# A change to a kernel

A Trainium2 kernel in Tile for eight cores. Each change is traced through the code before it is run; then its result is given, and at the end why.

## The inputs

From the reference program:

~~~python
D_MODEL = 1024
BATCH = 1
SEQ = 1024
DEPTH = 1
CHUNK = 64
POOL_WIDTH = D_MODEL // 2
POOL_WINDOWS = (2, 4, 8, 16)
N_POOL_GROUPS = len(POOL_WINDOWS)
POOL_GROUP = POOL_WIDTH // N_POOL_GROUPS
ATTN_WIDTH = D_MODEL - POOL_WIDTH
HEAD_DIM = 64
N_HEADS = ATTN_WIDTH // HEAD_DIM
Q_BLOCK = 128
IN_WIDTH = POOL_WIDTH + 3 * ATTN_WIDTH + N_HEADS
N_EXPERTS = 32
TOP_K = 4
D_EXPERT = D_MODEL
SWIGLU_LIMIT = 7.0
SWIGLU_ALPHA = 1.702
EXPERT_BLOCK = 128
RMS_EPS = 1e-5
kernel_name = 'hybrid_pool_fox_moe_block'
_drawn_inputs = setup_float32
def setup_float32(seed: int = 0) -> dict:
    key = jax.random.key(0)
    ks = jax.random.split(key, 16)
    f32 = jnp.float32
    L = DEPTH
    def nrm(k, shape, scale):
        return jax.random.normal(k, shape, f32) * scale
    return {
        'x': nrm(ks[0], (BATCH, SEQ, D_MODEL), 1.0),
        'g_mix': 1.0 + nrm(ks[1], (L, D_MODEL), 0.05),
        'w_in': nrm(ks[2], (L, D_MODEL, IN_WIDTH), D_MODEL ** -0.5),
        'b_forget': 2.0 + nrm(ks[3], (L, N_HEADS), 0.5),
        'w_pool': nrm(ks[4], (L, N_POOL_GROUPS, POOL_GROUP, POOL_GROUP), POOL_GROUP ** -0.5),
        'pool_scale': 1.0 + nrm(ks[5], (L, POOL_WIDTH), 0.1),
        'w_out': nrm(ks[6], (L, D_MODEL, D_MODEL), D_MODEL ** -0.5),
        'g_ffn': 1.0 + nrm(ks[7], (L, D_MODEL), 0.05),
        'w_router': nrm(ks[8], (L, D_MODEL, N_EXPERTS), D_MODEL ** -0.5),
        'b_router': nrm(ks[9], (L, N_EXPERTS), 0.01),
        'w_up': nrm(ks[10], (L, N_EXPERTS, D_MODEL, 2 * D_EXPERT), D_MODEL ** -0.5),
        'b_up': nrm(ks[11], (L, N_EXPERTS, 2 * D_EXPERT), 0.01),
        'w_down': nrm(ks[12], (L, N_EXPERTS, D_EXPERT, D_MODEL), D_EXPERT ** -0.5),
        'b_down': nrm(ks[13], (L, N_EXPERTS, D_MODEL), 0.01),
        'g_final': 1.0 + nrm(ks[14], (D_MODEL,), 0.05),
    }
def setup_float32(seed=0):
    import zlib
    import numpy as np
    out = dict(_drawn_inputs(seed))
    spreads = {}
    factors = {'b_up': 8.0, 'b_down': 8.0}
    for name, (base, spread) in spreads.items():
        noise = np.random.default_rng([zlib.crc32(name.encode()), seed]).standard_normal(out[name].shape)
        drawn = base * np.exp(spread * noise) if base else spread * noise
        out[name] = __import__('jax').numpy.asarray(drawn.astype(out[name].dtype))
    for name, factor in factors.items():
        out[name] = (out[name] * factor).astype(out[name].dtype)
    return out
def setup_inputs():
    return {k: jnp.asarray(v).astype(jnp.bfloat16) for k, v in setup_float32(0).items()}
~~~

## The kernel

This version passes the check below. Parts that the changes do not touch are left out, as marked.

~~~python
import numpy as np
import concourse.bass as bass
import concourse.tile as tile
from concourse import mybir
from concourse.kernels.custom_comms.mesh import tile_mesh_allgather_device, tile_mesh_alltoall_device
BF = mybir.dt.bfloat16
F32 = mybir.dt.float32
I32 = mybir.dt.int32
ALU = mybir.AluOpType
ACT = mybir.ActivationFunctionType
AX = mybir.AxisListType
P = 128
D = 1024
NT = 8
NK = 8
CAP = 176
RA = 96
RB = 32
NB = RB // 16
B1 = CAP - P
GROUPS = [list(range(8))]
ALL = ("core_a", "core_b", "hbm")
def input_shard_spec():
    return {
        "w_up": (None, ALL, None, None),
        "w_down": (None, ALL, None, None),
        "b_up": (None, ALL, None),
    }
def band_tables():
    out = np.zeros((4, P, 3, P), np.float32)
    i = np.arange(P)
    for g, w in enumerate((2, 4, 8, 16)):
        d = i[None, :] - i[:, None]
        inside = (d >= 0) & (d < w)
        cnt = np.minimum(i + 1, w).astype(np.float32)
        out[g, :, 0] = inside / cnt[None, :] - np.eye(P)
        out[g, :, 1] = inside / float(w) - np.eye(P)
        d = d + P
        out[g, :, 2] = ((d >= 0) & (d < w)) / float(w)
    return out
def kernel(tc, ins, outs):
    nc = tc.nc
    V, S, G, T, SP = nc.vector, nc.scalar, nc.gpsimd, nc.tensor, nc.sync
    out = outs[0]
    x = ins["x"]
    w_in = ins["w_in"]
    h2all = nc.dram_tensor("h2all", [1024, D], BF)
    ybufA = nc.dram_tensor("ybufA", [8 * RA, D], BF)
    ybufB = nc.dram_tensor("ybufB", [8 * RB, D], BF)
    band = nc.inline_tensor(band_tables(), name="band")
    def after(later, earlier, why):
        tc.add_manual_dep(later.ins, earlier.ins.name, mybir.DependencyInfo(mybir.DependencyClass.Sync, mybir.DependencyReason.DATA), reason=why)
    pid = SP.partition_id()
    pida = S.partition_id()
    pidg = G.partition_id()
    pidv = V.partition_id()
    with (
        tc.sbuf_pool(name="const", bufs=1) as cp,
        tc.sbuf_pool(name="wring", bufs=24) as wp,
        tc.sbuf_pool(name="keep", bufs=1) as kp,
        tc.psum_pool(name="ps", bufs=8) as pp,
    ):
        def bank(dt=F32):
            return pp.tile([P, 512], F32, name="b") if dt is F32 else pp.tile([P, 1024], BF, name="b")
        order = {mybir.EngineType.PE, mybir.EngineType.DVE, mybir.EngineType.Activation}
        side = []
        def fill(n=1):
            for _ in range(n):
                if side:
                    side.pop(0)()
        x_own = kp.tile([P, D], BF, name="x_own")
        yrp = kp.tile([P, 8, 64], BF, name="yrp")
        yra = kp.tile([P, 8, 64], BF, name="yra")
        wor = kp.tile([P, 8, 64], BF, name="wor")
        x1 = kp.tile([P, D], F32, name="x1")
        h2 = kp.tile([P, D], BF, name="h2")
        gates = kp.tile([P, 32], F32, name="gates")
        mown = kp.tile([P, 32], BF, name="mown")
        mall = kp.tile([P, 8, 32], BF, name="mall")
        gfin = kp.tile([P, D], BF, name="gfin")
        buc = kp.tile([P, 4, 16], F32, name="buc")
        ysa = kp.tile([P, 8, 64], BF, name="ysa")
        ysp = kp.tile([P, 8, 64], BF, name="ysp")
        worh = kp.tile([P, 64], BF, name="worh")
        warm = cp.tile([P, 512], BF, name="warm")
        V.memset(warm[:], 0.0)
        ident = cp.tile([P, P], BF, name="ident")
        V.memset(ident[:], 1.0)
        G.affine_select(out=ident[:], in_=ident[:], pattern=[[-1, P]], compare_op=ALU.is_equal, fill=0.0, base=0, channel_multiplier=1)
        mhalf = cp.tile([P, 1], F32, name="mhalf")
        G.memset(mhalf[:], -0.5)
        maskS = cp.tile([P, P], BF, name="maskS")
        maskT = cp.tile([P, P], BF, name="maskT")
        triF = cp.tile([P, P], F32, name="triF")
        triB = cp.tile([P, P], BF, name="triB")
        onesF = cp.tile([P, P], F32, name="onesF")
        onesB = cp.tile([P, P], BF, name="onesB")
        iota1 = cp.tile([P, CAP], F32, name="iota1")
        iota1b = cp.tile([P, CAP], BF, name="iota1b")
        iota0b = cp.tile([P, P], BF, name="iota0b")
        iotap = cp.tile([P, 1], F32, name="iotap")
        fl3 = cp.tile([P, 8, 4], F32, name="fl3")
        fl8 = cp.tile([P, 4, 8], F32, name="fl8")
        tv = cp.tile([P, 4, 8, 4], BF, name="tv")
        with (
            tc.sbuf_pool(name="own", bufs=1) as op,
        ):
            wo = op.tile([P, 8, 1024], BF, name="wo")
            gf = op.tile([P, D], BF, name="gf")
            wr = op.tile([P, NK, 32], BF, name="wr")
            br = op.tile([P, 32], BF, name="br")
            gr = op.tile([P, NK, 64], BF, name="gr")
            with (
                tc.sbuf_pool(name="front", bufs=1) as fp,
                tc.sbuf_pool(name="fx", bufs=8) as xp,
                tc.sbuf_pool(name="fy", bufs=2) as yp,
            ):
                wall = fp.tile([P, NK, 257], BF, name="wall")
                wsrc = w_in[0].rearrange("(k p) c -> p k c", p=P)
                wu = fp.tile([P, NK, P], BF, name="wu")
# ... lines 121 to 123 left out
                S.dma_start(out=wall[:, :, 128:192], in_=wsrc[:, :, bass.ds(1536 + pida * 64, 64)])
                S.dma_start(out=wall[:, :, 192:193], in_=wsrc[:, :, bass.ds(2048 + pida, 1)])
                xts = []
                rows = fp.tile([P, P], BF, name="rows")
                for t in range(NT):
                    xt = xp.tile([P, D], BF, name="xt")
                    SP.dma_start(out=xt[:], in_=x[0, t * P : (t + 1) * P, :])
                    if t == 0:
                        SP.dma_start(out=rows[0:8, :], in_=ins["g_mix"][0].rearrange("(k p) -> k p", p=P))
                        SP.dma_start(out=rows[8:16, :], in_=ins["g_ffn"][0].rearrange("(k p) -> k p", p=P))
                        SP.dma_start(out=rows[16:80, :], in_=ins["b_up"][0].rearrange("e (f p) -> (e f) p", p=P))
                    xts.append(xt)
                wpool = fp.tile([P, 64], BF, name="wpool")
                G.dma_start(out=wpool[:], in_=ins["w_pool"][0, bass.ds(pidg // 2, 1), :, bass.ds((pidg % 2) * 64, 64)].rearrange("o c d -> (o c) d"))
                bf_t = fp.tile([P, 1], BF, name="bf_t")
                G.dma_start(out=bf_t[:], in_=ins["b_forget"][0:1, bass.ds(pidg, 1)].partition_broadcast(P))
                bandt = fp.tile([P, 3, P], BF, name="bandt")
                G.dma_start(out=bandt[:], in_=band[bass.ds(pidg // 2, 1), :, :, :].rearrange("o p a b -> p (o a) b"))
                wo_own = fp.tile([P, D], BF, name="wo_own")
                SP.dma_start(out=wo_own[:], in_=ins["w_out"][0, bass.ds(pid * P, P), :])
                SP.dma_start(out=wr[:], in_=ins["w_router"][0].rearrange("(k p) e -> p k e", p=P))
                SP.dma_start(out=x_own[:], in_=x[0, bass.ds(pid * P, P), :])
                psc = fp.tile([P, 64], BF, name="psc")
                SP.dma_start(out=psc[:], in_=ins["pool_scale"][0:1, bass.ds(pid * 64, 64)].partition_broadcast(P))
                for h in range(2):
                    SP.dma_start(out=wo[:, 4 * h : 4 * h + 4, :], in_=ins["w_out"][0].rearrange("(k p) d -> p k d", p=P)[:, 4 * h : 4 * h + 4, :])
                SP.dma_start(out=gf[:], in_=ins["g_ffn"][0:1, :].partition_broadcast(P))
                SP.dma_start(out=br[:], in_=ins["b_router"][0:1, :].partition_broadcast(P))
                zero = kp.tile([P, D], BF, name="zero")
                V.memset(zero[:], 0.0)
                wup_t, wdn_t, wdma = [], [], []
                def load_expert(e):
                    ups, dns = [], []
                    for j in range(8):
                        w = wp.tile([P, 2048], BF, name="w")
                        wdma.append(SP.dma_start(out=w[:], in_=ins["w_up"][0, e, j * P : (j + 1) * P, :]))
                        ups.append(w)
                    for j in range(4):
                        w = wp.tile([P, 2, 1024], BF, name="w")
                        wdma.append(SP.dma_start(out=w[:], in_=ins["w_down"][0, e].rearrange("(k p) c -> p k c", p=P)[:, 2 * j : 2 * j + 2, :]))
                        dns.append(w)
                    wup_t.append(ups)
                    wdn_t.append(dns)
                load_expert(0)
                for j in range(2, 12):
                    after(wdma[j], wdma[j - 2], "pace")
                SP.dma_start(out=gfin[:], in_=ins["g_final"][:].unsqueeze(0).partition_broadcast(P))
                sums = fp.tile([P, NT], F32, name="sums")
                rstd = fp.tile([P, NT], F32, name="rstd")
                xT = fp.tile([P, NT, NK, P], BF, name="xT")
                vau = fp.tile([P, NT, 65], BF, name="vau")
                G.memset(vau[:, :, 64:65], 1.0)
                zh = fp.tile([P, NT, 64], BF, name="zh")
                zl = fp.tile([P, NT, 64], BF, name="zl")
                z = fp.tile([P, NT], F32, name="z")
                qa = fp.tile([68, 1024], BF, name="qa")
                ka = fp.tile([68, 1024], BF, name="ka")
                V.memset(qa[64:68, :], 1.0)
                az = fp.tile([P, NT], F32, name="az")
                ez = fp.tile([P, NT], F32, name="ez")
                lz = fp.tile([P, NT], F32, name="lz")
                lf = fp.tile([P, NT], F32, name="lf")
                le = fp.tile([P, NT + 1], F32, name="le")
                G.memset(le[:, 0:1], 0.0)
                c4 = fp.tile([P, NT, 4], BF, name="c4")
                G.memset(c4[:], 1.0)
                n4 = fp.tile([P, NT, 4], BF, name="n4")
                G.memset(n4[:], 1.0)
                r0 = fp.tile([P, NT], F32, name="r0")
                r1 = fp.tile([P, NT], F32, name="r1")
                mx = fp.tile([P, NT, 2], F32, name="mx")
                ri = fp.tile([P, NT], F32, name="ri")
                gcol = fp.tile([P, 16], F32, name="gcol")
                wuT = fp.tile([P, NK * P], BF, name="wuT")
                bff = fp.tile([P, 1], F32, name="bff")
                grf = fp.tile([P, NK, 32], F32, name="grf")
                pvs, pqs, qks, pts = {}, {}, {}, {}
                def sq(t):
                    junk = fp.tile([P, D], BF, name="junk")
                    S.activation(junk[:], xts[t][:], ACT.Square, accum_out=sums[:, t : t + 1])
                    G.tensor_scalar(sums[:, t : t + 1], sums[:, t : t + 1], 1.0 / D, 1e-5, ALU.mult, ALU.add)
                    G.tensor_tensor(rstd[:, t : t + 1], sums[:, t : t + 1], mhalf[:], ALU.pow)
                def tr(t):
                    ps = bank(BF)
                    for k in range(NK):
                        T.transpose(ps[:, k * P : (k + 1) * P], xts[t][:, k * P : (k + 1) * P], ident[:])
                    V.tensor_copy(xT[:, t, :, :].rearrange("p k c -> p (k c)"), ps[:])
                def proj(t):
                    pv = bank()
                    for k in range(NK):
                        T.matmul(pv[:, 0:257], xT[:, t, k, :], wall[:, k, :], start=(k == 0), stop=(k == NK - 1))
                    rt = rstd[:, t : t + 1]
                    qk = yp.tile([P, P], BF, name="qk")
                    S.activation(qk[:], pv[:, 0:P], ACT.Copy, scale=rt)
                    qks[t] = qk
                    V.tensor_scalar(z[:, t : t + 1], pv[:, 192:193], rt, bff[:, 0:1], ALU.mult, ALU.add)
                    V.tensor_scalar(vau[:, t, 0:64], pv[:, 128:192], rt, None, ALU.mult)
                    V.tensor_scalar(zh[:, t, :], pv[:, 193:257], rt, None, ALU.mult)
                    V.scalar_tensor_tensor(zl[:, t, :], pv[:, 193:257], rt, zh[:, t, :], ALU.mult, ALU.subtract)
                def qkt(t):
                    pq = bank(BF)
                    T.transpose(pq[:, 0:P], qks[t][:], ident[:])
                    S.activation(qa[0:64, t * P : (t + 1) * P], pq[0:64, 0:P], ACT.Copy, scale=0.125)
                    S.copy(ka[0:64, t * P : (t + 1) * P], pq[64:128, 0:P])
                def decay1(h):
                    s = slice(h * 4, h * 4 + 4)
                    S.activation(az[:, s], z[:, s], ACT.Abs)
                    S.activation(ez[:, s], az[:, s], ACT.Exp, scale=-1.0)
                    S.activation(lz[:, s], ez[:, s], ACT.Ln, bias=1.0)
                def decay2(h):
                    a, b = h * 4, h * 4 + 4
                    s = slice(a, b)
                    V.scalar_tensor_tensor(lf[:, s], z[:, s], 0.0, lz[:, s], ALU.min, ALU.subtract)
                    V.tensor_tensor_scan(le[:, a + 1 : b + 1], onesF[:, 0:4], lf[:, s], le[:, a : a + 1], ALU.mult, ALU.add)
                def decay3(h):
                    a, b = h * 4, h * 4 + 4
                    s = slice(a, b)
                    pc = bank()
                    T.matmul(pc[:, 0:4], triF[:], lf[:, s], start=True, stop=False)
                    T.matmul(pc[:, 0:4], onesF[:], le[:, s], start=False, stop=True)
                    V.tensor_scalar(c4[:, s, 0], pc[:, 0:4], -1.0, None, ALU.mult)
                    V.scalar_tensor_tensor(r0[:, s], pc[:, 0:4], -1.0, c4[:, s, 0], ALU.mult, ALU.subtract)
                    V.tensor_copy(c4[:, s, 1], r0[:, s])
                    V.tensor_tensor(r1[:, s], r0[:, s], c4[:, s, 1], ALU.subtract)
                    V.tensor_copy(c4[:, s, 2], r1[:, s])
                def decay4(h):
                    a, b = h * 4, h * 4 + 4
                    pk = bank()
                    for t in range(a, b):
                        T.matmul(pk[64:68, (t - a) * P : (t - a + 1) * P], c4[:, t, :], ident[:], start=True, stop=True)
                    V.tensor_copy(ka[64:68, a * P : b * P], pk[64:68, :])
                def att_s(i):
                    w = (i + 1) * P
                    qs = slice(i * P, w)
                    for c, a in enumerate(range(0, w, 512)):
                        b = min(a + 512, w)
                        ps = bank()
                        T.matmul(ps[:, 0 : b - a], qa[0:67, qs], ka[0:67, a:b], start=True, stop=(b != w))
                        if b == w:
                            T.matmul(ps[:, i * P - a : w - a], ident[:], maskS[:], start=False, stop=True)
                        if i < 4:
                            V.tensor_reduce(n4[:, i, 3:4], ps[:, 0 : b - a], axis=AX.X, op=ALU.max, negate=True)
                        else:
                            V.tensor_reduce(mx[:, i, c : c + 1], ps[:, 0 : b - a], axis=AX.X, op=ALU.max)
                    if i >= 4:
                        V.tensor_reduce(n4[:, i, 3:4], mx[:, i, :], axis=AX.X, op=ALU.max, negate=True)
                def att_n(i):
                    pn = bank()
                    T.matmul(pn[64:68, 0:P], n4[:, i, :], ident[:], start=True, stop=True)
                    V.tensor_copy(qa[64:68, i * P : (i + 1) * P], pn[64:68, 0:P])
                def att_e(i):
                    w = (i + 1) * P
                    qs = slice(i * P, w)
                    pT = yp.tile([P, 1024], BF, name="pT")
                    for a in range(0, i + 1, 4):
                        b = min(a + 4, i + 1)
                        ps2 = bank()
                        for kt in range(a, b):
                            T.matmul(ps2[:, (kt - a) * P : (kt - a + 1) * P], ka[0:68, kt * P : (kt + 1) * P], qa[0:68, qs], start=True, stop=(kt < i))
                        if b == i + 1:
                            T.matmul(ps2[:, (i - a) * P : (i - a + 1) * P], ident[:], maskT[:], start=False, stop=True)
                        S.activation(pT[:, a * P : b * P], ps2[:, 0 : (b - a) * P], ACT.Exp)
                    pts[i] = pT
                def att_v(i):
                    py = bank()
                    for kt in range(i + 1):
                        T.matmul(py[:, 0:65], pts[i][:, kt * P : (kt + 1) * P], vau[:, kt, :], start=(kt == 0), stop=(kt == i))
                    V.reciprocal(ri[:, i : i + 1], py[:, 64:65])
                    V.tensor_scalar(ysa[:, i, :], py[:, 0:64], ri[:, i : i + 1], None, ALU.mult)
                def pool():
                    ppl = bank()
                    for t in range(NT):
                        o = ppl[:, t * 64 : (t + 1) * 64]
                        cur = bandt[:, 0 if t == 0 else 1, :]
                        T.matmul(o, cur, zh[:, t, :], start=True, stop=False)
                        T.matmul(o, cur, zl[:, t, :], start=False, stop=(t == 0))
                        if t:
                            T.matmul(o, bandt[:, 2, :], zh[:, t - 1, :], start=False, stop=False)
                            T.matmul(o, bandt[:, 2, :], zl[:, t - 1, :], start=False, stop=True)
                    V.tensor_tensor(ysp[:], ppl[:].rearrange("p (t c) -> p t c", t=8), psc[:].unsqueeze(1).to_broadcast([P, 8, 64]), ALU.mult)
                yTs = {}
                scr = op.tile([P, 1], F32, name="scr")
                def foldT(src, base):
                    ps = bank(BF)
                    for c in range(4):
                        T.transpose(ps[:, c * P : (c + 1) * P], src[:].rearrange("p r c -> p (r c)")[:, c * P : (c + 1) * P], ident[:])
                    yTs[base] = yT = op.tile([P, 512], BF, name="yT%d" % base)
                    V.tensor_copy(yT[:, 0:256], ps[:, 0:256])
                    S.copy(yT[:, 256:512], ps[:, 256:512])
                def foldX(base, start, stop):
                    for hh in range(2):
                        for c in range(4):
                            T.matmul(pxs[hh][:], yTs[base][:, c * P : (c + 1) * P], wo[:, base + c, hh * 512 : (hh + 1) * 512], start=(start and c == 0), stop=(stop and c == 3))
                def foldL(base, stop):
                    for c in range(4):
                        T.matmul(plg[:, 0:64], yTs[base][:, c * P : (c + 1) * P], wor[:, base + c, :], start=False, stop=(stop and c == 3))
                with tc.manual_schedule(engines=order):
# ... lines 321 to 326 left out
                    def hot(n, w=512):
                        for _ in range(n):
                            T.matmul(pwm[:, 0:w], warm[:, 0:P], warm[:, 0:w], start=True, stop=True)
# ... lines 330 to 359 left out
                    proj(1)
                    sq(4)
                    tr(4)
                    qkt(1)
                    proj(2)
                    sq(5)
                    tr(5)
                    qkt(2)
                    proj(3)
                    decay1(0)
                    sq(6)
                    tr(6)
                    qkt(3)
                    proj(4)
                    decay2(0)
                    sq(7)
                    tr(7)
                    qkt(4)
                    decay3(0)
                    proj(5)
                    decay4(0)
                    qkt(5)
                    proj(6)
                    att_s(0)
                    att_s(1)
                    qkt(6)
                    proj(7)
                    decay1(1)
                    att_n(0)
                    att_s(2)
                    qkt(7)
                    att_n(1)
                    att_s(3)
                    decay2(1)
                    att_e(0)
                    att_n(2)
                    att_e(1)
                    decay3(1)
                    att_n(3)
                    pool()
                    tile_mesh_alltoall_device(tc, yrp[:], ysp[:], replica_groups=GROUPS, stream="p")
                    G.memset(triB[:], 1.0)
                    G.affine_select(out=triB[:], in_=triB[:], pattern=[[1, P]], compare_op=ALU.is_gt, fill=0.0, base=0, channel_multiplier=-1)
                    G.memset(onesB[:], 1.0)
                    G.iota(iota1[:], pattern=[[1, CAP]], base=1, channel_multiplier=0, allow_small_or_imprecise_dtypes=True)
                    G.tensor_copy(iota1b[:], iota1[:])
                    G.tensor_scalar(iota0b[:], iota1[:, 0:P], -1.0, None, ALU.add)
                    G.iota(iotap[:], pattern=[[0, 1]], base=0, channel_multiplier=1, allow_small_or_imprecise_dtypes=True)
                    G.memset(fl3[:], 1.0)
                    G.memset(fl3[:, :, 0:1], 0.0)
                    G.memset(fl3[:, :, 3:4], 0.0)
                    G.memset(fl8[:], 1.0)
                    G.memset(fl8[:, :, 0:1], 0.0)
                    G.memset(tv[:, :, :, 3:4], 1.0)
                    for t in range(8):
                        G.memset(tv[:, :, t, 0:1], float(t * P))
                    G.tensor_copy(tv[:, :, :, 1:2].rearrange("p e t o -> p (e t o)"), iotap[:].to_broadcast([P, 32]))
                    att_e(2)
                    decay4(1)
                    att_v(0)
                    att_e(3)
                    att_v(1)
                    att_s(4)
                    att_s(5)
                    att_n(4)
                    att_v(2)
                    att_s(6)
                    att_n(5)
                    att_e(4)
                    att_v(3)
                    V.tensor_tensor(grf[:], wr[:], gcol[:, 8:16].unsqueeze(2).to_broadcast([P, NK, 32]), ALU.mult)
                    S.copy(gr[:, :, 0:32], grf[:])
                    V.tensor_tensor(gr[:, :, 32:64], grf[:], gr[:, :, 0:32], ALU.subtract)
# ... lines 433 to 435 left out
                    woT = fp.tile([P, D], BF, name="junk")
# ... lines 437 to 445 left out
                    wf = fp.tile([P, 64], F32, name="wf")
# ... lines 447 to 456 left out
                    xoT = op.tile([P, D], BF, name="xoT")
# ... lines 458 to 469 left out
            with tc.manual_schedule(engines=order):
# ... lines 471 to 477 left out
                ss = op.tile([P, 2], F32, name="ss")
                jk = op.tile([P, D], BF, name="jk")
# ... lines 480 to 483 left out
                lg = op.tile([P, 32], F32, name="lg")
                lg0 = op.tile([P, 32], F32, name="lg0")
                V.tensor_copy(lg0[:], plg[:, 0:32])
                V.tensor_tensor(lg[:], plg[:, 32:64], lg0[:], ALU.add)
                s1 = op.tile([P, 1], F32, name="s1")
                V.tensor_scalar(s1[:], ss[:, 0:1], 1.0 / D, 1e-5, ALU.mult, ALU.add)
                V.scalar_tensor_tensor(s1[:], ss[:, 1:2], 1.0 / D, s1[:], ALU.mult, ALU.add)
                rs = op.tile([P, 1], F32, name="rs")
                G.tensor_tensor(rs[:], s1[:], mhalf[:], ALU.pow)
                V.scalar_tensor_tensor(lg[:], lg[:], rs[:, 0:1], br[:], ALU.mult, ALU.add)
                m8 = op.tile([P, 8], F32, name="m8")
# ... lines 495 to 501 left out
                nm = op.tile([P, 1], F32, name="nm")
                V.tensor_scalar(nm[:], m8[:, 0:1], -1.0, None, ALU.mult)
                eg = op.tile([P, 32], F32, name="eg")
                S.activation(eg[:], lg[:], ACT.Exp, bias=nm[:, 0:1])
                gs = op.tile([P, 1], F32, name="gs")
# ... lines 507 to 509 left out
        with (
            tc.sbuf_pool(name="moe", bufs=1, reuse_waits="tile") as mp,
            tc.sbuf_pool(name="moe2", bufs=2, reuse_waits="tile") as m2,
            tc.sbuf_pool(name="moex", bufs=4, reuse_waits="tile") as m4,
            tc.sbuf_pool(name="moe3", bufs=3, reuse_waits="tile") as m3,
        ):
            bd = mp.tile([32, D], BF, name="bd")
            SP.dma_start(out=bd[:], in_=ins["b_down"][0])
            mo = mp.tile([P, 4, 8], BF, name="mo")
            rkcn = mp.tile([P, 2, 4, 8], F32, name="rkcn")
            rk, cn = rkcn[:, 0], rkcn[:, 1]
            cnT = mp.tile([P, 8, 4], F32, name="cnT")
            ic = mp.tile([P, 4, 8], F32, name="ic")
            pos = mp.tile([P, 4, 8], F32, name="pos")
            ir = mp.tile([P, 8, 4], F32, name="ir")
            rw = mp.tile([P, 4, 8], F32, name="rw")
            big = mp.tile([P, 4, 8], F32, name="big")
            b16 = mp.tile([P, 8], F32, name="b16")
            sf_, si_, xs_, xT_ = {}, {}, {}, {}
            def route():
                V.tensor_copy(mo[:], mall[:, :, bass.ds(pidv * 4, 4)].rearrange("p t e -> p e t"))
                pr = bank()
                mof = mo[:].rearrange("p e t -> p (e t)")
                T.matmul(pr[:, 0:32], triB[:], mof, start=True, stop=True)
                T.matmul(pr[:, 32:64], onesB[:], mof, start=True, stop=True)
                V.tensor_copy(rkcn[:].rearrange("p a e t -> p (a e t)"), pr[:, 0:64])
                V.tensor_tensor_scan(ic[:].rearrange("p e t -> p (e t)"), fl8[:].rearrange("p e t -> p (e t)"), cn.rearrange("p e t -> p (e t)"), 0.0, ALU.mult, ALU.add)
                V.tensor_tensor(pos[:], ic[:], cn, ALU.subtract)
                V.tensor_tensor(pos[:], pos[:], rk, ALU.add)
                V.scalar_tensor_tensor(pos[:], pos[:], 1.0, mo[:], ALU.add, ALU.mult)
            def route2():
                V.tensor_copy(cnT[:], cn.rearrange("p e t -> p t e"))
                V.tensor_tensor_scan(ir[:].rearrange("p t e -> p (t e)"), fl3[:].rearrange("p t e -> p (t e)"), cnT[:].rearrange("p t e -> p (t e)"), 0.0, ALU.mult, ALU.add)
                V.tensor_tensor(ir[:], ir[:], cnT[:], ALU.subtract)
                V.tensor_tensor(rw[:], ir[:].rearrange("p t e -> p e t"), rk, ALU.add)
                V.tensor_scalar(big[:, 0:3, :], rw[:, 0:3, :], float(RA), 8192.0, ALU.is_ge, ALU.mult)
                V.tensor_scalar(big[:, 3, :], rw[:, 3, :], float(RB), 8192.0, ALU.is_ge, ALU.mult)
                V.tensor_scalar(b16[:], rw[:, 3, :], 16.0, 112.0, ALU.is_ge, ALU.mult)
                V.tensor_tensor(rw[:, 3, :], rw[:, 3, :], b16[:], ALU.add)
                V.tensor_tensor(tv[:, :, :, 2], rw[:], big[:], ALU.max)
            ohs = {}
            def hot(n):
                for _ in range(n):
                    T.matmul(pwm[:], warm[:, 0:P], warm[:], start=True, stop=True)
            def onehot(e):
                ohs[e] = (mp if e == 0 else m2).tile([P, 8, CAP], BF, name="oh")
                for t in range(8):
                    V.tensor_scalar(ohs[e][:, t, :], iota1b[:], pos[:, e, t : t + 1], None, ALU.is_equal)
            def count_in(e, pi, a, b):
                sf = sf_[e]
                for blk, n in ((0, P), (1, B1)):
                    o = blk * 4
                    for t in range(8):
                        T.matmul(pi[0:n, o + a : o + b], ohs[e][:, t, blk * P : blk * P + n], tv[:, e, t, a:b], start=(t == 0), stop=(t == 7))
                V.tensor_copy(sf[:, a:b], pi[:, a:b])
                V.tensor_copy(sf[0:B1, 4 + a : 4 + b], pi[0:B1, 4 + a : 4 + b])
            def index(e, w):
                sf_[e] = sf = m4.tile([P, 8], F32, name="sf")
                gi = m4.tile([P, 2], I32, name="gi")
                xs = m4.tile([P, 2, D], BF, name="xs")
                count_in(e, bank(), 0, w)
                V.tensor_tensor(gi[:, 0:1], sf[:, 0:1], sf[:, 1:2], ALU.add)
                V.tensor_tensor(gi[0:B1, 1:2], sf[0:B1, 4:5], sf[0:B1, 5:6], ALU.add)
                gd = []
                for b, n in ((0, P), (1, B1)):
                    gd.append(G.indirect_dma_start(out=xs[0:n, b, :], out_offset=None, in_=h2all[:, :], in_offset=bass.IndirectOffsetOnAxis(ap=gi[0:n, b : b + 1], axis=0)))
                xs_[e] = xs
                return gd
            def slots(e):
                sf = sf_[e]
                si = m4.tile([P, 2], I32, name="si")
                if e == 0:
                    count_in(0, bank(), 2, 4)
                for b, n in ((0, P), (1, B1)):
                    o = b * 4
                    V.tensor_scalar(sf[0:n, o : o + 1], sf[0:n, o : o + 1], (RA if e < 3 else 16) / 128.0, None, ALU.mult)
                    V.tensor_tensor(sf[0:n, o + 2 : o + 3], sf[0:n, o : o + 1], sf[0:n, o + 2 : o + 3], ALU.add)
                    V.tensor_scalar(sf[0:n, o + 3 : o + 4], sf[0:n, o + 3 : o + 4], -8192.0, 8192.0, ALU.mult, ALU.add)
                    V.tensor_tensor(si[0:n, b : b + 1], sf[0:n, o + 2 : o + 3], sf[0:n, o + 3 : o + 4], ALU.add)
                si_[e] = si
            def xpose(e):
                xTe = m2.tile([P, NK, CAP], BF, name="xTe")
                for b, n in ((0, P), (1, B1)):
                    ps = bank(BF)
                    for k in range(NK):
                        T.transpose(ps[:, k * P : k * P + n], xs_[e][0:n, b, k * P : (k + 1) * P], ident[0:n, 0:n])
                    V.tensor_copy(xTe[:, :, b * P : b * P + n], ps[:].rearrange("p (k c) -> p k c", k=NK)[:, :, 0:n])
                xT_[e] = xTe
            ats = {}
            def up(e):
                at = m2.tile([P, NK, CAP], BF, name="at")
                prev = None
                for f in range(8):
                    pg = bank()
                    for hh in range(2):
                        for k in range(NK):
                            T.matmul(pg[:, hh * 256 : hh * 256 + CAP], wup_t[e][k][:, hh * 1024 + f * P : hh * 1024 + (f + 1) * P], xT_[e][:, k, :], start=(k == 0), stop=(k == NK - 1))
                    gg = m3.tile([P, CAP], BF, name="gg")
                    V.tensor_scalar(gg[:], pg[:, 0:CAP], buc[:, e, f : f + 1], 7.0, ALU.add, ALU.min)
                    ll = m3.tile([P, CAP], BF, name="ll")
                    V.tensor_scalar(ll[:], pg[:, 256 : 256 + CAP], buc[:, e, 8 + f : 9 + f], 8.0, ALU.add, ALU.min)
                    sg = m3.tile([P, CAP], BF, name="sg")
                    S.activation(sg[:], gg[:], ACT.Silu, scale=1.702)
                    if prev:
                        V.scalar_tensor_tensor(at[:, f - 1, :], prev[0][:], -6.0, prev[1][:], ALU.max, ALU.mult)
                    prev = (ll, sg)
                    fill()
                V.scalar_tensor_tensor(at[:, 7, :], prev[0][:], -6.0, prev[1][:], ALU.max, ALU.mult)
                ats[e] = at
            def scatter(e, b, n, ye):
                yb = ybufA if e < 3 else ybufB
                lim = 8 * (RA if e < 3 else RB) - 1
                G.indirect_dma_start(out=yb[:, :], out_offset=bass.IndirectOffsetOnAxis(ap=si_[e][0:n, b : b + 1], axis=0), in_=ye[0:n, :], in_offset=None, bounds_check=lim, oob_is_err=False)
            def down(e):
                at = ats[e]
                pd = bank()
                for dt in range(8):
                    for f in range(8):
                        T.matmul(pd[:, dt * B1 : (dt + 1) * B1], wdn_t[e][f // 2][:, f % 2, dt * P : (dt + 1) * P], at[:, f, P:CAP], start=(f == 0), stop=(f == 7))
                yt = m2.tile([P, 8 * B1], BF, name="yt")
                S.activation(yt[:], pd[:, 0 : 8 * B1], ACT.Copy, scale=1.0 / 1.702)
                ye0 = m2.tile([P, D], BF, name="ye0")
                for hh in range(2):
                    py = bank()
                    for f in range(8):
                        T.matmul(py[:], at[:, f, 0:P], wdn_t[e][f // 2][:, f % 2, hh * 512 : (hh + 1) * 512], start=(f == 0), stop=(f == 7))
                    if hh == 0:
                        ps = bank(BF)
                        for k in range(NK):
                            T.transpose(ps[0:B1, k * P : (k + 1) * P], yt[:, k * B1 : (k + 1) * B1], ident[:])
                        S.activation(ye0[:, 0:512], py[:], ACT.Copy, scale=1.0 / 1.702)
                        ye1 = m2.tile([P, D], BF, name="ye1")
                        S.copy(ye1[0:B1, 0:512], ps[0:B1, 0:512])
                        V.tensor_copy(ye1[0:B1, 512:1024], ps[0:B1, 512:1024])
                        scatter(e, 1, B1, ye1)
                    else:
                        S.activation(ye0[:, 512:768], py[:, 0:256], ACT.Copy, scale=1.0 / 1.702)
                        V.tensor_scalar(ye0[:, 768:1024], py[:, 256:512], 1.0 / 1.702, None, ALU.mult)
                        scatter(e, 0, P, ye0)
            rco = mp.tile([P, 64], F32, name="rco")
            iro = mp.tile([P, 32], F32, name="iro")
            smA = mp.tile([RA, 8, P], BF, name="smA")
            smB = mp.tile([P, NB, P], BF, name="smB")
            amB = mp.tile([P, NB, 8, 16], BF, name="amB")
            gb = mp.tile([P, 32], BF, name="gb")
            gT = mp.tile([32, P], BF, name="gT")
            def own_rank():
                po = bank()
                T.matmul(po[:, 0:32], triB[:], mown[:], start=True, stop=True)
                T.matmul(po[:, 32:64], onesB[:], mown[:], start=True, stop=True)
                V.tensor_copy(rco[:], po[:, 0:64])
                V.tensor_tensor_scan(iro[:], fl3[:].rearrange("p t e -> p (t e)"), rco[:, 32:64], 0.0, ALU.mult, ALU.add)
                V.tensor_tensor(iro[:], iro[:], rco[:, 32:64], ALU.subtract)
                V.tensor_tensor(iro[:], iro[:], rco[:, 0:32], ALU.add)
                V.tensor_copy(gb[:], gates[:])
            ams = {}
            def comb1(c):
                am = m2.tile([P, 3, RA], BF, name="am")
                for j in range(3):
                    q = c * 4 + j
                    G.tensor_scalar(am[:, j, :], iota0b[:, 0:RA], iro[:, q : q + 1], gates[:, q : q + 1], ALU.is_equal, ALU.mult)
                q = c * 4 + 3
                G.tensor_scalar(amB[:, :, c, :], iota0b[:, 0:RB].rearrange("p (b i) -> p b i", b=NB), iro[:, q : q + 1], gates[:, q : q + 1], ALU.is_equal, ALU.mult)
                ams[c] = am
            def comb2(c):
                pcm = bank()
                for j in range(3):
                    T.matmul(pcm[0:RA, 0:P], ams[c][:, j, :], ident[:], start=(j == 0), stop=(j == 2))
                S.copy(smA[:, c, :], pcm[0:RA, 0:P])
            def combB():
                pcb = bank()
                for b in range(NB):
                    T.matmul(pcb[:, b * P : (b + 1) * P], amB[:, b].rearrange("p c i -> p (c i)"), ident[:], start=True, stop=True)
                S.copy(smB[:].rearrange("p b t -> p (b t)"), pcb[:, 0 : NB * P])
                ptg = bank(BF)
                T.transpose(ptg[0:32, 0:P], gb[:], ident[:])
                V.tensor_copy(gT[:], ptg[0:32, 0:P])
            gat = mp.tile([P, 8, D], BF, name="gat")
            yrB = mp.tile([P, NB, D], BF, name="yrB")
            with tc.manual_schedule(engines=order):
# ... lines 690 to 708 left out
                for e in range(2, 4):
                    load_expert(e)
                for j in range(15, len(wdma)):
                    after(wdma[j], gd[1], "weights after the gather") if j < 17 else after(wdma[j], wdma[j - 2], "pace")
                xpose(0)
                slots(0)
                side += [own_rank, lambda: slots(1), lambda: comb1(0), lambda: comb1(1), lambda: slots(2), lambda: slots(3)]
                up(0)
                xpose(1)
                down(0)
                for c in range(8):
                    side.append(lambda c=c: (comb2(c), comb1(c + 2) if c < 6 else None))
                side.append(combB)
                up(1)
                xpose(2)
# ... lines 724 to 731 left out
                down(3)
                for hh in range(2):
                    sl = slice(hh * 512, (hh + 1) * 512)
                    T.matmul(pfs[hh][:], gT[:], bd[:, sl], start=True, stop=False)
                    for c in range(8):
                        T.matmul(pfs[hh][:], smA[:, c, :], gat[0:RA, c, sl], start=False, stop=False)
                for b in range(NB):
                    tile_mesh_alltoall_device(tc, yrB[:, b, :], ybufB[b * P : (b + 1) * P, :], "R (S p) f -> S (R p) f", replica_groups=GROUPS, stream="yb%d" % b)
                x2 = mp.tile([P, D], F32, name="x2")
                s2 = mp.tile([P, 2], F32, name="s2")
                for hh in range(2):
                    sl = slice(hh * 512, (hh + 1) * 512)
                    for b in range(NB):
                        T.matmul(pfs[hh][:], smB[:, b, :], yrB[:, b, sl], start=False, stop=(b == NB - 1))
                    V.tensor_tensor(x2[:, sl], pfs[hh][:], x1[:, sl], ALU.add)
                    j2 = m2.tile([P, 512], BF, name="j2")
                    S.activation(j2[:], x2[:, sl], ACT.Square, accum_out=s2[:, hh : hh + 1])
                s3 = mp.tile([P, 1], F32, name="s3")
                V.tensor_scalar(s3[:], s2[:, 0:1], 1.0 / D, 1e-5, ALU.mult, ALU.add)
                V.scalar_tensor_tensor(s3[:], s2[:, 1:2], 1.0 / D, s3[:], ALU.mult, ALU.add)
                r2 = mp.tile([P, 1], F32, name="r2")
                G.tensor_tensor(r2[:], s3[:], mhalf[:], ALU.pow)
                fin = mp.tile([P, D], BF, name="fin")
# ... lines 755 to 761 left out
~~~

## The check

Each version is built for the chip and then run in the instruction-level simulator with its race detector on. The run must end, and the outputs must be finite and agree with the reference within bounds. A version can fail by a data race, a semaphore race, a deadlock, NaN or inf, wrong values, a read of memory that it has not written, or a refusal by the build. The simulator fills memory that was never written with NaN and refuses most reads of bytes that still belong to an earlier tile. Tile gives a tile its slot at its first write; tiles of one tag take their slots in the order in which the code first writes them, while other ready work may be reordered; a deadlock over slots is found when the kernel is built.

## Change 1, to the kernel above

~~~diff
--- before.py
+++ after.py
@@ -19,13 +19,8 @@
 NB = RB // 16
 B1 = CAP - P
 GROUPS = [list(range(8))]
-ALL = ("core_a", "core_b", "hbm")
 def input_shard_spec():
-    return {
-        "w_up": (None, ALL, None, None),
-        "w_down": (None, ALL, None, None),
-        "b_up": (None, ALL, None),
-    }
+    return {}
 def band_tables():
     out = np.zeros((4, P, 3, P), np.float32)
     i = np.arange(P)
@@ -48,6 +43,7 @@
     ybufA = nc.dram_tensor("ybufA", [8 * RA, D], BF)
     ybufB = nc.dram_tensor("ybufB", [8 * RB, D], BF)
     band = nc.inline_tensor(band_tables(), name="band")
+    before = nc.inline_tensor(np.tril(np.ones((8, 8), np.float32), -1), name="before")
     def after(later, earlier, why):
         tc.add_manual_dep(later.ins, earlier.ins.name, mybir.DependencyInfo(mybir.DependencyClass.Sync, mybir.DependencyReason.DATA), reason=why)
     pid = SP.partition_id()
@@ -102,6 +98,8 @@
         fl3 = cp.tile([P, 8, 4], F32, name="fl3")
         fl8 = cp.tile([P, 4, 8], F32, name="fl8")
         tv = cp.tile([P, 4, 8, 4], BF, name="tv")
+        bmask = cp.tile([P, 8], F32, name="bmask")
+        limit = cp.tile([P, 8, 4], F32, name="limit")
         with (
             tc.sbuf_pool(name="own", bufs=1) as op,
         ):
@@ -131,7 +129,7 @@
                     if t == 0:
                         SP.dma_start(out=rows[0:8, :], in_=ins["g_mix"][0].rearrange("(k p) -> k p", p=P))
                         SP.dma_start(out=rows[8:16, :], in_=ins["g_ffn"][0].rearrange("(k p) -> k p", p=P))
-                        SP.dma_start(out=rows[16:80, :], in_=ins["b_up"][0].rearrange("e (f p) -> (e f) p", p=P))
+                        SP.dma_start(out=rows[16:80, :], in_=ins["b_up"][0, bass.ds(pid * 4, 4), :].rearrange("e (f p) -> (e f) p", p=P))
                     xts.append(xt)
                 wpool = fp.tile([P, 64], BF, name="wpool")
                 G.dma_start(out=wpool[:], in_=ins["w_pool"][0, bass.ds(pidg // 2, 1), :, bass.ds((pidg % 2) * 64, 64)].rearrange("o c d -> (o c) d"))
@@ -139,6 +137,7 @@
                 G.dma_start(out=bf_t[:], in_=ins["b_forget"][0:1, bass.ds(pidg, 1)].partition_broadcast(P))
                 bandt = fp.tile([P, 3, P], BF, name="bandt")
                 G.dma_start(out=bandt[:], in_=band[bass.ds(pidg // 2, 1), :, :, :].rearrange("o p a b -> p (o a) b"))
+                G.dma_start(out=bmask[:], in_=before[bass.ds(pidg, 1), :].partition_broadcast(P))
                 wo_own = fp.tile([P, D], BF, name="wo_own")
                 SP.dma_start(out=wo_own[:], in_=ins["w_out"][0, bass.ds(pid * P, P), :])
                 SP.dma_start(out=wr[:], in_=ins["w_router"][0].rearrange("(k p) e -> p k e", p=P))
@@ -156,11 +155,11 @@
                     ups, dns = [], []
                     for j in range(8):
                         w = wp.tile([P, 2048], BF, name="w")
-                        wdma.append(SP.dma_start(out=w[:], in_=ins["w_up"][0, e, j * P : (j + 1) * P, :]))
+                        wdma.append(SP.dma_start(out=w[:], in_=ins["w_up"][0, bass.ds(pid * 4 + e, 1), j * P : (j + 1) * P, :].rearrange("o p c -> p (o c)")))
                         ups.append(w)
                     for j in range(4):
                         w = wp.tile([P, 2, 1024], BF, name="w")
-                        wdma.append(SP.dma_start(out=w[:], in_=ins["w_down"][0, e].rearrange("(k p) c -> p k c", p=P)[:, 2 * j : 2 * j + 2, :]))
+                        wdma.append(SP.dma_start(out=w[:], in_=ins["w_down"][0, bass.ds(pid * 4 + e, 1), 2 * j * P : (2 * j + 2) * P, :].rearrange("o (k p) c -> p (o k) c", p=P)))
                         dns.append(w)
                     wup_t.append(ups)
                     wdn_t.append(dns)
@@ -366,36 +365,31 @@
                     tr(5)
                     qkt(2)
                     proj(3)
-                    decay1(0)
                     sq(6)
                     tr(6)
                     qkt(3)
+                    sq(7)
                     proj(4)
-                    decay2(0)
-                    sq(7)
+                    decay1(0)
                     tr(7)
                     qkt(4)
+                    decay2(0)
+                    proj(5)
                     decay3(0)
-                    proj(5)
-                    decay4(0)
                     qkt(5)
                     proj(6)
+                    decay4(0)
+                    qkt(6)
+                    proj(7)
                     att_s(0)
                     att_s(1)
-                    qkt(6)
-                    proj(7)
-                    decay1(1)
+                    qkt(7)
                     att_n(0)
                     att_s(2)
-                    qkt(7)
                     att_n(1)
+                    decay1(1)
                     att_s(3)
-                    decay2(1)
-                    att_e(0)
                     att_n(2)
-                    att_e(1)
-                    decay3(1)
-                    att_n(3)
                     pool()
                     tile_mesh_alltoall_device(tc, yrp[:], ysp[:], replica_groups=GROUPS, stream="p")
                     G.memset(triB[:], 1.0)
@@ -408,18 +402,25 @@
                     G.memset(fl3[:], 1.0)
                     G.memset(fl3[:, :, 0:1], 0.0)
                     G.memset(fl3[:, :, 3:4], 0.0)
+                    G.memset(limit[:, :, 0:3], float(RA))
+                    G.memset(limit[:, :, 3:4], float(RB))
                     G.memset(fl8[:], 1.0)
                     G.memset(fl8[:, :, 0:1], 0.0)
                     G.memset(tv[:, :, :, 3:4], 1.0)
                     for t in range(8):
                         G.memset(tv[:, :, t, 0:1], float(t * P))
                     G.tensor_copy(tv[:, :, :, 1:2].rearrange("p e t o -> p (e t o)"), iotap[:].to_broadcast([P, 32]))
+                    decay2(1)
+                    att_n(3)
+                    decay3(1)
+                    att_e(0)
+                    att_e(1)
                     att_e(2)
                     decay4(1)
+                    att_e(3)
                     att_v(0)
-                    att_e(3)
+                    att_s(4)
                     att_v(1)
-                    att_s(4)
                     att_s(5)
                     att_n(4)
                     att_v(2)
@@ -662,6 +663,75 @@
                 V.tensor_tensor(iro[:], iro[:], rco[:, 32:64], ALU.subtract)
                 V.tensor_tensor(iro[:], iro[:], rco[:, 0:32], ALU.add)
                 V.tensor_copy(gb[:], gates[:])
+            gpre = mp.tile([P, 32], F32, name="gpre")
+            ov = mp.tile([P, 32], F32, name="ov")
+            ovb = mp.tile([P, 32], BF, name="ovb")
+            gover = mp.tile([P, 32], F32, name="gover")
+            nover = mp.tile([P, 33], I32, name="nover")
+            novf = mp.tile([P, 1], F32, name="novf")
+            gtm = mp.tile([P, 32, 8], F32, name="gtm")
+            def overflow1():
+                pc = bank()
+                T.matmul(pc[:, 0:256], onesB[:], mall[:].rearrange("p r e -> p (r e)"), start=True, stop=True)
+                V.tensor_tensor(gtm[:], pc[:, 0:256].rearrange("p (r e) -> p e r", r=8), bmask[:].unsqueeze(1).to_broadcast([P, 32, 8]), ALU.mult)
+                V.tensor_reduce(gpre[:], gtm[:], axis=AX.X, op=ALU.add)
+                V.tensor_tensor(gpre[:], gpre[:], rco[:, 0:32], ALU.add)
+            def overflow2():
+                V.tensor_tensor(ov[:], iro[:], limit[:].rearrange("p t e -> p (t e)"), ALU.is_ge)
+                V.scalar_tensor_tensor(ov[:], gpre[:], float(CAP), ov[:], ALU.is_ge, ALU.max)
+                V.tensor_tensor(ovb[:], ov[:], mown[:], ALU.mult)
+                V.scalar_tensor_tensor(gover[:], ovb[:], 1.0 / 1.702, gates[:], ALU.mult, ALU.mult)
+                po = bank()
+                T.matmul(po[:, 0:32], onesB[:], ovb[:], start=True, stop=True)
+                V.tensor_copy(nover[:, 0:32], po[:, 0:32])
+                V.tensor_reduce(novf[:], po[:, 0:32], axis=AX.X, op=ALU.add)
+                V.tensor_copy(nover[:, 32:33], novf[:])
+            def own_expert(fb, spare, hT, e):
+                bu = fb.tile([16, P], BF, name="bu")
+                SP.dma_start(out=bu[:], in_=ins["b_up"][0, bass.ds(e, 1), :].rearrange("o (f p) -> (o f) p", p=P))
+                pb = bank(BF)
+                T.transpose(pb[:, 0:16], bu[:], ident[0:16, 0:16])
+                bc = fb.tile([P, 16], F32, name="bc")
+                V.tensor_copy(bc[:], pb[:, 0:16])
+                V.tensor_scalar(bc[:, 8:16], bc[:, 8:16], 1.0, None, ALU.add)
+                py = [bank(), bank()]
+                for f in range(8):
+                    wf_ = spare[1][:].rearrange("p (k h c) -> p k h c", k=NK, h=2)
+                    for hh in range(2):
+                        SP.dma_start(out=wf_[:, :, hh, :], in_=ins["w_up"][0, bass.ds(e, 1), :, hh * 1024 + f * P : hh * 1024 + (f + 1) * P].rearrange("o (k p) c -> p (o k) c", p=P))
+                    wd_ = spare[2][:, 0:1024]
+                    SP.dma_start(out=wd_, in_=ins["w_down"][0, bass.ds(e, 1), f * P : (f + 1) * P, :].rearrange("o p c -> p (o c)"))
+                    pg = bank()
+                    for hh in range(2):
+                        for k in range(NK):
+                            T.matmul(pg[:, hh * P : (hh + 1) * P], wf_[:, k, hh, :], hT[:, k, :], start=(k == 0), stop=(k == NK - 1))
+                    gg = fb.tile([P, P], BF, name="gg")
+                    V.tensor_scalar(gg[:], pg[:, 0:P], bc[:, f : f + 1], 7.0, ALU.add, ALU.min)
+                    ll = fb.tile([P, P], BF, name="ll")
+                    V.tensor_scalar(ll[:], pg[:, P : 2 * P], bc[:, 8 + f : 9 + f], 8.0, ALU.add, ALU.min)
+                    sg = fb.tile([P, P], BF, name="sg")
+                    S.activation(sg[:], gg[:], ACT.Silu, scale=1.702)
+                    at = fb.tile([P, P], BF, name="at")
+                    V.scalar_tensor_tensor(at[:], ll[:], -6.0, sg[:], ALU.max, ALU.mult)
+                    for hh in range(2):
+                        T.matmul(py[hh][:], at[:], wd_[:, hh * 512 : (hh + 1) * 512], start=(f == 0), stop=(f == 7))
+                gcol_ = fb.tile([P, 1], F32, name="gc")
+                V.tensor_copy(gcol_[:], gover[:, bass.ds(e, 1)])
+                for hh in range(2):
+                    sl = slice(hh * 512, (hh + 1) * 512)
+                    V.scalar_tensor_tensor(x1[:, sl], py[hh][:], gcol_[:, 0:1], x1[:, sl], ALU.mult, ALU.add)
+            def own_overflow():
+                some = nc.values_load(nover[0:1, 32:33], min_val=0, max_val=4096)
+                spare = [wp.tile([P, 2048], BF, name="w") for _ in range(3)]
+                with tc.If(some > 0):
+                    with tc.sbuf_pool(name="fb", bufs=1, reuse_waits="tile") as fb:
+                        hT = spare[0][:, 0:1024].rearrange("p (k c) -> p k c", k=NK)
+                        ph = bank(BF)
+                        for k in range(NK):
+                            T.transpose(ph[:, k * P : (k + 1) * P], h2[:, k * P : (k + 1) * P], ident[:])
+                        V.tensor_copy(spare[0][:, 0:1024], ph[:])
+                        with tc.For_i(0, 32, 1) as e:
+                            own_expert(fb, spare, hT, e)
             ams = {}
             def comb1(c):
                 am = m2.tile([P, 3, RA], BF, name="am")
@@ -712,7 +782,7 @@
                     after(wdma[j], gd[1], "weights after the gather") if j < 17 else after(wdma[j], wdma[j - 2], "pace")
                 xpose(0)
                 slots(0)
-                side += [own_rank, lambda: slots(1), lambda: comb1(0), lambda: comb1(1), lambda: slots(2), lambda: slots(3)]
+                side += [own_rank, overflow1, lambda: slots(1), overflow2, lambda: comb1(0), lambda: comb1(1), lambda: slots(2), lambda: slots(3)]
                 up(0)
                 xpose(1)
                 down(0)
@@ -737,6 +807,7 @@
                         T.matmul(pfs[hh][:], smA[:, c, :], gat[0:RA, c, sl], start=False, stop=False)
                 for b in range(NB):
                     tile_mesh_alltoall_device(tc, yrB[:, b, :], ybufB[b * P : (b + 1) * P, :], "R (S p) f -> S (R p) f", replica_groups=GROUPS, stream="yb%d" % b)
+                own_overflow()
                 x2 = mp.tile([P, D], F32, name="x2")
                 s2 = mp.tile([P, 2], F32, name="s2")
                 for hh in range(2):
~~~

### Trace

1. The diff, in order.
- `input_shard_spec` returns `{}`, so `w_up`, `w_down` and `b_up` arrive whole, like `x`.
- New inline DRAM tensor `before`, [8, 8].
- New const tiles `bmask` [P, 8] and `limit` [P, 8, 4].
- `rows[16:80]` and the `load_expert` sources are indexed by `pid * 4`.
- A Pool DMA fills `bmask`.
- Attention and decay steps are reordered; `limit` gets Pool memsets.
- New moe tiles; new `overflow1`, `overflow2`, `own_expert` and `own_overflow`, the last taking three tiles of tag `w`.
- `side` grows from 6 to 8 entries; `own_overflow()` comes before `x2`.

2. Weights. Do cores still see their own four experts? `route` takes `mall[:, :, bass.ds(pidv * 4, 4)]`, so core c owns experts 4c to 4c+3, and `pid * 4 + e` gives 0..3 on core 0, 12..15 on core 3 and 28..31 on core 7. All lie inside 32. `w_up` slice [1, 128, 2048] becomes [128, 2048]. `w_down` rows `2*j*P : (2*j+2)*P` become [128, 2, 1024] with k = 2; for j = 3 they are rows 768..1023, the old slice. The size-1 `o` has the same placement as in `"o p a b -> p (o a) b"`. `b_up` [4, 2048] becomes 64 rows, and `rows[16:80]` holds 64.

3. `bmask`. Row pid of `tril(-1)` is 1 for r < pid: all 0 on core 0, ones at 0..2 on core 3, ones at 0..6 on core 7. The source has one row and is broadcast over 128 partitions in fp32, the destination's dtype, so no cast arises. The DMA writes every partition before `overflow1` reads it.

4. Reordered attention: are producers still ahead of consumers?
- `decay1(0)` needs z 0:4; `proj(3)` precedes it. `decay3(0)` follows `decay2(0)`, and `decay4(0)` precedes `att_s(0)`.
- `att_s(3)` reads `ka[0:67, 0:512]`, complete after `qkt(3)` and `decay4(0)`.
- `decay1(1)` follows `proj(7)`. `decay2(1)` starts from `le[:, 4]`, which `decay2(0)` wrote as le 1:5.
- `att_e(3)` needs `qa` rows 64:68 of block 3; `att_n(3)` comes earlier. `att_s(4)` needs `ka[64:67, 512:640]`; `decay4(1)` comes earlier.
- `pool()` needs `zh` and `zl` of all eight blocks; `proj(7)` precedes it.
- `qk` has two slots, and each `proj(t)` is followed by `qkt(t)` before `proj(t+1)`, so one is pending at a time.

5. The `pT` ring has two slots, yet `att_e(0)` to `att_e(3)` now precede `att_v(0)`. Is this a cycle? PE order is scores(2), `decay4(1)`, scores(3), att_v(0), att_s(4), att_v(1). ACT order is exp(0), exp(1), exp(2), exp(3). exp(2) waits for att_v(0) to free pT(0); exp(3) waits for att_v(1). PE reaches att_v(0) with pT(0) written by exp(0), which ACT did before stalling. PE could stall only for banks. At att_v(0) the held ones are at most `pwm`, the two score banks, `pk` and `py`, five of eight. att_s(4) adds two, for seven, and VectorE frees `pk`, `py` and those two without needing ACT. att_v(1) reads pT(1), from exp(1). So exp(2) and then exp(3) proceed. The printed order has no cycle; lines 321 to 326 and 433 to 469, which may hold other banks, are left out.

6. `side`. `up(0)` calls `fill()` eight times: own_rank, overflow1, slots(1), overflow2, comb1(0), comb1(1), slots(2), slots(3). All eight leave in `up(0)`. `ams[0]` therefore exists before `comb2(0)` in `up(1)`. `slots(1)` precedes `down(1)`.

7. `overflow1` and `overflow2`. The matmul output is 256 fp32 columns, half a bank. `gtm` is [P, 32, 8], and the rearrange gives e then r. One PSUM input per VectorE operation, the limit the Trainium skill sets under PSUM. `rco` and `iro` come from own_rank, earlier in `side`. `gpre` becomes the earlier cores' count plus the own rank, and `>= 176` matches zero-based CAP. `limit` in (t, e) order is 96, 96, 96, 32, matching `big` in `route2`: `fl3` restarts at e = 0 and e = 3. Masking by `mown` leaves only chosen pairs; `gover` carries the 1/1.702 of `down`. `nover` columns 0:32 and 32:33 are all written, and the load reads column 32.

8. Does the branch change values? If no pair overflows, the count is 0, the block is skipped and `x1` is untouched. If some do, the dropped contributions are added: in `own_expert`, `hT` is the transposed own `h2`, gates and limits repeat `up` (7.0, 8.0, -6.0, silu scale 1.702), and `b_up` rows 8..15 get +1 as the shift `ll` requires. The down bias stays in `gT` by `bd`. Both outcomes agree with the reference.

9. Slots and banks in the branch. The spare tiles are numbers 49 to 51 of a 24-slot tag; predecessors are read by experts' matmuls that PE already issued ahead, so their release depends on nothing in the branch. Each is written before use: spare[0] by the VectorE copy; spare[1] by two DMAs covering h = 0, 1; spare[2] on columns 0:1024, the only ones read. Banks: two `pfs`, possibly `pwm`, `pb`, two `py`, `pg` make seven, with `ph` released after its copy. Accumulating groups that are open at the same time sit in separate banks, so a `start` clears no other open group's bits. `pfs` groups stay open across the branch in their own banks.

10. Space, in bytes per partition, 32-byte padding. wring 98304; const 5376; keep 18496; moe 36480 plus new 1664 (128+128+64+128+160+32+1024); moe2 14912 × 2 = 29824; moex 4192 × 4 = 16768; moe3 3168. Sum 210080. Pool `fb`: 256 + 64 + 4 × 256 + 32 = 1376, total 211456. The limit is about 208 KiB, about 212,800, so about 1,300 remain. Tiles on left-out lines 690 to 708 and 755 to 761 cannot be counted.

11. Ordering at the branch. `values_load` reads `nover`, a tile whose writers Tile tracks. In the loop, `wf_` DMAs overwrite spare[1] after matmuls of the previous f, again tracked; the back edge is a full barrier. `x1` is updated in the branch and read by the `x2` additions afterwards, through the same tile. Operands: `bu` transpose [16, P] to [P, 16] with `ident[0:16, 0:16]`; the pointer scalar `gcol_` is [P, 1] fp32. All are legal.

12. Weighing. No printed line gives a certain fault. The riskiest access is exp(2) and exp(3) into the two-slot `pT`; it closes because `att_v(0)` and `att_v(1)` on PE need only exp(0) and exp(1). Residual doubt lies in the thin space margin and in building a conditional loop inside the manual schedule. The forecast is a pass.

Verdict before the run: it passes the check (chance of passing: 69 in 100).

### Result

The version deadlocked.

~~~text
concourse.bass_interp.DeadlockException: Deadlock detected!
Tile b_2879 (needed by I-2875, BassTileConditionalBlock from kernel.py::726) is waiting for a slot of tag 'b' (without tag= or offset=, a tile's tag is its name) of pool 'ps' (bufs=8); only 2 of that tag's slots are held (by b_2717, b_2718), but this control-flow block can't start until as many are free as its body uses.
If the tiles on a line above must be live at the same time, raise bufs= for their tag or give some of them another tag.
Core 0, ins I-3157, InstMatmult from kernel.py::816 deadlocked waiting for instruction I-2875, BassTileConditionalBlock from kernel.py::726 to start in instruction I-3157
Core 0, ins I-3158, InstMatmult from kernel.py::816 deadlocked waiting for instruction I-3157, InstMatmult from kernel.py::816 to start in instruction I-3158
Core 0, ins I-3159, InstTensorTensor from kernel.py::817 deadlocked waiting for instruction I-3158, InstMatmult from kernel.py::816 to complete in instruction I-3159
Core 0, ins I-3159, InstTensorTensor from kernel.py::817 deadlocked waiting for instruction I-3152, InstTensorScalarPtr from kernel.py::722 to complete in instruction I-3159
Core 0, ins I-3159, InstTensorTensor from kernel.py::817 deadlocked waiting for instruction I-2875, BassTileConditionalBlock from kernel.py::726 to start in instruction I-3159
Core 0, ins I-3161, InstActivation from kernel.py::819 deadlocked waiting for instruction I-3159, InstTensorTensor from kernel.py::817 to complete in instruction I-3161
Core 0, ins I-3161, InstActivation from kernel.py::819 deadlocked waiting for instruction I-2875, BassTileConditionalBlock from kernel.py::726 to start in instruction I-3161
Core 0, ins I-3162, InstMatmult from kernel.py::816 deadlocked waiting for instruction I-3158, InstMatmult from kernel.py::816 to start in instruction I-3162
Core 0, ins I-3164, InstTensorTensor from kernels/tile_own_24189e101d
~~~

## Trying a fix

The message blames tag `b`: block I-2875, the branch of `own_overflow`, needs `b_2879` while only `b_2717` and `b_2718`, likely the two `pfs`, hold slots. Six are free, so its body must ask for more. It creates `ph`, `pb`, two `py` and, since `for f in range(8)` unrolls, eight `pg`: twelve tiles, which can spread over all eight slots. Step 9 counted live tiles only. The matmuls I-3157 and I-3158 on `smB` come after the block, yet must close the `pfs` groups before `x2` reads and releases them, which makes a circle. The new call and `pg` set it off. The repair can bring the body to six slots or fewer. One `pg` for all f gives five; moving the call would rest on left-out lines. The printed code has no other conditional block.

~~~diff
--- before.py
+++ after.py
@@ -696,4 +696,5 @@
                 V.tensor_scalar(bc[:, 8:16], bc[:, 8:16], 1.0, None, ALU.add)
                 py = [bank(), bank()]
+                pg = bank()
                 for f in range(8):
                     wf_ = spare[1][:].rearrange("p (k h c) -> p k h c", k=NK, h=2)
@@ -702,5 +703,4 @@
                     wd_ = spare[2][:, 0:1024]
                     SP.dma_start(out=wd_, in_=ins["w_down"][0, bass.ds(e, 1), f * P : (f + 1) * P, :].rearrange("o p c -> p (o c)"))
-                    pg = bank()
                     for hh in range(2):
                         for k in range(NK):
~~~

The body now names `ph`, `pb`, two `py` and one `pg`, five against six free, so the block can start beside `pfs`. Reusing `pg` makes the matmuls of f + 1 wait for the two VectorE reads of f, which precede `at` and the `py` matmuls, so no circle arises. SBUF use is unchanged. The remaining risk is a second fault in the branch or loop that the deadlock hid, such as the spare `w` tiles first written inside it. Chance of passing: 80 in 100.

The patched version passed the check.

The pass confirms that the block can start with one `pg` beside the two held slots; the patched version was not run on a chip. It does not show whether any core entered the branch, nor how many slots the first body asked for beyond the six that were free. The patch cures the fault for the check and keeps the whole change. It adds one dependency, of the up matmuls of the next f on the VectorE reads of `pg`, an order that the `py` matmuls between them on PE already gave. That `pfs` held the slots rests on left-out lines.

## Why change 1 failed

The rule that decides the case comes from the message: a control-flow block "can't start until as many are free as its body uses", for each tag. It does not wait slot by slot as an ordinary instruction does. Before the change nothing printed held a conditional block, so each `bank()` could wait for its own slot while later work freed others. The circle stands whatever `some` is, since the block has to start even when its body would be skipped.

On a chip. The build stops while the instructions are being ordered, so no program exists and nothing reaches a chip.

The trace in hindsight. Step 9 went wrong: "two `pfs`, possibly `pwm`, `pb`, two `py`, `pg` make seven, with `ph` released after its copy". It took `pg` once, as if slots rotated inside the block, and did not ask what the block needs before it may start. The message also settles its "possibly `pwm`": only two slots were held at the block.

The unrolled loop and the matmuls on `smB` after `own_overflow()` are printed. With the start rule they point at the fault; that the body uses more than 6 slots is what the message adds.

Step 12 forecast a pass, which was wrong, and named the `pT` ring as the riskiest access; its doubt about "building a conditional loop inside the manual schedule" was nearer the fault. That ring does not appear in the printed part of the message, and its order is unchanged in the patched version. The space sum of step 10 recounts correctly, 211456 of about 212,800 bytes for the printed tiles. The "thin space margin" was not the cause.

To carry over. When a change adds an If or a device loop under Tile, count every tile its body uses per tag, wherever it is created and unrolled Python trips included, and compare with the slots left by other tiles live across the block. That count is an upper bound, since the rule counts slots and a tag has only `bufs` of them: a body within the slots left meets the start rule, and one above them needs a closer look. Peak liveness inside the body can be too low: counted as in step 9 it is at most 5 here (`ph`, `pb`, two `py`, one `pg`), which would have fitted in 6.
